# A change to a kernel

A Trainium2 kernel in Tile. Each change is traced through the code before it is run; then its result is given, and at the end why.

## The inputs

From the reference program:

~~~python
D_MODEL = 1024
BATCH = 1
SEQ = 2048
DEPTH = 1
DEC_BATCH = 8
DEC_SEQ = 8
PAST_LEN = 16384
PAGE_SIZE = 128
D_MIX = 2 * D_MODEL
W_POOL = D_MIX // 2
W_LRU = D_MIX - W_POOL
POOL_WINDOWS = (2, 4, 8, 16)
N_POOL_GROUPS = 4
POOL_GROUP = W_POOL // N_POOL_GROUPS
POOL_BUF = 15
LRU_HEADS = 8
LRU_HEAD_DIM = W_LRU // LRU_HEADS
CONV_WIDTH = 4
CONV_BUF = CONV_WIDTH - 1
LRU_C = 8.0
NORM_EPS = 1e-6
D_IN = 2 * W_POOL + 2 * W_LRU
kernel_name = "hymba_pool_rglru_decoder_step"
_drawn_inputs = setup_inputs
def setup_inputs(seed: int = 0) -> dict:
    key = jax.random.key(seed)
    ks = jax.random.split(key, 20)
    f32 = jnp.float32
    a0 = jax.random.uniform(ks[15], (DEPTH, W_LRU), f32, 0.9, 0.999)
    a_base = a0 ** (1.0 / LRU_C)
    return {
        "x_prompt": jax.random.normal(ks[0], (BATCH, SEQ, D_MODEL), f32),
        "x_sample": jax.random.normal(ks[1], (DEC_BATCH, DEC_SEQ, D_MODEL), f32),
        "state_pool": jax.random.normal(ks[2], (DEPTH, DEC_BATCH, POOL_BUF, W_POOL), f32),
        "state_conv": jax.random.normal(ks[3], (DEPTH, DEC_BATCH, CONV_BUF, W_LRU), f32),
        "state_lru": 0.5 * jax.random.normal(ks[4], (DEPTH, DEC_BATCH, W_LRU), f32),
        "norm_pre": 1.0 + 0.1 * jax.random.normal(ks[5], (DEPTH, D_MODEL), f32),
        "norm_post": 1.0 + 0.1 * jax.random.normal(ks[6], (DEPTH, D_MODEL), f32),
        "w_in": jax.random.normal(ks[7], (DEPTH, D_MODEL, D_IN), f32) * D_MODEL ** -0.5,
        "pool_w": jax.random.normal(ks[8], (DEPTH, N_POOL_GROUPS, POOL_GROUP, POOL_GROUP), f32) * POOL_GROUP ** -0.5,
        "pool_scale": 1.0 + 0.1 * jax.random.normal(ks[9], (DEPTH, W_POOL), f32),
        "conv_w": jax.random.normal(ks[10], (DEPTH, CONV_WIDTH, W_LRU), f32) * CONV_WIDTH ** -0.5,
        "conv_b": 0.02 * jax.random.normal(ks[11], (DEPTH, W_LRU), f32),
        "lru_wa": jax.random.normal(ks[12], (DEPTH, LRU_HEADS, LRU_HEAD_DIM, LRU_HEAD_DIM), f32) * LRU_HEAD_DIM ** -0.5,
        "lru_ba": 0.02 * jax.random.normal(ks[13], (DEPTH, W_LRU), f32),
        "lru_wx": jax.random.normal(ks[14], (DEPTH, LRU_HEADS, LRU_HEAD_DIM, LRU_HEAD_DIM), f32) * LRU_HEAD_DIM ** -0.5,
        "lru_bx": 0.02 * jax.random.normal(ks[16], (DEPTH, W_LRU), f32),
        "lru_lam": jnp.log(a_base) - jnp.log1p(-a_base),
        "w_out": jax.random.normal(ks[17], (DEPTH, D_MIX, D_MODEL), f32) * D_MIX ** -0.5,
    }
def setup_inputs(seed=0):
    import zlib
    import numpy as np
    out = dict(_drawn_inputs(seed))
    spreads = {}
    factors = {'lru_ba': 8.0, 'lru_bx': 7.673}
    for name, (base, spread) in spreads.items():
        noise = np.random.default_rng([zlib.crc32(name.encode()), seed]).standard_normal(out[name].shape)
        drawn = base * np.exp(spread * noise) if base else spread * noise
        out[name] = __import__('jax').numpy.asarray(drawn.astype(out[name].dtype))
    for name, factor in factors.items():
        out[name] = (out[name] * factor).astype(out[name].dtype)
    return out
~~~

## The kernel

This version passes the check below. Parts that the changes do not touch are left out, as marked.

~~~python
import math
from contextlib import ExitStack
import numpy as np
import concourse.bass as bass
import concourse.tile as tile
from concourse import mybir
from concourse._compat import with_exitstack
F32 = mybir.dt.float32
F32R = mybir.dt.float32r
I32 = mybir.dt.int32
AF = mybir.ActivationFunctionType
ALU = mybir.AluOpType
P = 128
D = 1024
KT = D // P
T_P = 2048
N_S, S_S = 8, 8
T_ALL = T_P + N_S * S_S
CW = 426
CHUNKS = [(s, min(s + CW, T_ALL)) for s in range(0, T_ALL, CW)]
NCH = len(CHUNKS)
LAST = NCH - 1
XO = 16
XR = [(s - (XO if e == T_ALL else 0), e) for s, e in CHUNKS]
assert all(b - a <= CW for a, b in XR)
PW = T_P - CHUNKS[LAST][0]
PB = 15
CB = 3
SP_ST = PB + S_S
SC_ST = CB + S_S
W_LRU_LAST = PW + N_S * SC_ST
TW = max(PB + CW, W_LRU_LAST, 512)
EW = max(PB + CW, PB + PW + N_S * SP_ST, 512)
NG = 4
WINDOWS = (2, 4, 8, 16)
NH = 8
NBLK = 16
EPS = 1e-6
LOG2E = 1.4426950408889634
LN2_HI = 0.693359375
LN2_LO = -2.12194440e-4
ROUND = 12582912.0
PIECE = 512
C_SCALE, C_CW, C_CB, C_BA, C_BX, C_LAM, C_NP = 0, 8, 40, 48, 56, 64, 72
N_PAR = 80
WIN_LATE = (3,)
T3, T1, T2, T4 = range(4)
# ... lines 48 to 56 stand in the diff
N_TT = (T_ALL + P - 1) // P
@with_exitstack
def hymba_kernel(
    ctx: ExitStack,
    tc: tile.TileContext,
    xt: bass.AP,
    x: bass.AP,
    w_in: bass.AP,
    w_pair: bass.AP,
    w_pt: bass.AP,
    pool_w: bass.AP,
    lru_w: bass.AP,
    w_out: bass.AP,
    par: bass.AP,
    norm_post: bass.AP,
    st_pool: bass.AP,
    st_conv: bass.AP,
    st_lru: bass.AP,
    y: bass.AP,
    o_pool: bass.AP,
    o_conv: bass.AP,
    o_lru: bass.AP,
):
    nc = tc.nc
    sb = ctx.enter_context(tc.tile_pool(name="sb", bufs=1))
    ps = ctx.enter_context(tc.tile_pool(name="ps", bufs=4, space=bass.MemoryType.PSUM))
    def t_tile(name, dtype=F32):
        return sb.tile([P, TW], dtype, tag="t", bufs=T_BUFS, name=name)
    def e_tile(name):
        return sb.tile([P, EW], F32, tag="e", bufs=E_BUFS, name=name)
    def raw_tile(name):
        return sb.tile([P, 512], F32, tag="raw", bufs=RAW_BUFS, name=name)
    def half_tile(name, dtype=F32R):
        return sb.tile([P, 2, 4 * P], dtype, tag="whl", bufs=8, name=name)
    def z_psum(name):
        return ps.tile([P, 512], F32, tag="z", bufs=4, name=name)
    def s_psum(name):
        return ps.tile([P, 512], F32, tag="s", bufs=4, name=name)
    def split(hi, lo, src, hi_eng, lo_eng):
        if hi_eng is nc.scalar:
            hi_eng.copy(out=hi, in_=src)
        else:
            hi_eng.tensor_copy(out=hi, in_=src)
# ... lines 100 to 120 left out
    def softplus4():
        lam = parT[:, C_LAM:C_LAM + NH]
        V = nc.vector
# ... lines 124 to 126 left out
        V.tensor_scalar(out=m, in0=lam, scalar1=-1.0, scalar2=0.0, op0=ALU.mult, op1=ALU.max)
        V.scalar_tensor_tensor(out=z, in0=lam, scalar=-1.0, in1=lam, op0=ALU.mult, op1=ALU.max)
        V.tensor_scalar(out=n, in0=z, scalar1=LOG2E, scalar2=126.0, op0=ALU.mult, op1=ALU.min)
        V.tensor_scalar(out=n, in0=n, scalar1=ROUND, scalar2=-ROUND, op0=ALU.add, op1=ALU.add)
        V.scalar_tensor_tensor(out=r, in0=n, scalar=LN2_HI, in1=z, op0=ALU.mult, op1=ALU.subtract)
        V.scalar_tensor_tensor(out=r, in0=n, scalar=LN2_LO, in1=r, op0=ALU.mult, op1=ALU.add)
        V.tensor_scalar(out=r, in0=r, scalar1=-1.0, scalar2=None, op0=ALU.max)
        V.tensor_scalar(out=q, in0=r, scalar1=1.0 / math.factorial(8), scalar2=None, op0=ALU.mult)
        for i in range(7, 0, -1):
            V.scalar_tensor_tensor(out=q, in0=q, scalar=1.0 / math.factorial(i), in1=r, op0=ALU.add, op1=ALU.mult)
        V.tensor_scalar(out=n, in0=n, scalar1=-1.0, scalar2=127.0, op0=ALU.mult, op1=ALU.add)
        V.tensor_copy(out=n8, in_=n)
        V.tensor_scalar(out=n8, in0=n8, scalar1=23, scalar2=None, op0=ALU.logical_shift_left)
        V.scalar_tensor_tensor(out=e, in0=q, scalar=1.0, in1=n8.bitcast(F32), op0=ALU.add, op1=ALU.mult)
        V.tensor_scalar(out=q, in0=e, scalar1=2.0, scalar2=None, op0=ALU.add)
        V.reciprocal(out=q, in_=q)
        V.tensor_tensor(out=e, in0=e, in1=q, op=ALU.mult)
        V.tensor_tensor(out=r, in0=e, in1=e, op=ALU.mult)
        V.tensor_scalar(out=q, in0=r, scalar1=1.0 / 15, scalar2=None, op0=ALU.mult)
        for i in range(6, 0, -1):
            V.scalar_tensor_tensor(out=q, in0=q, scalar=1.0 / (2 * i + 1), in1=r, op0=ALU.add, op1=ALU.mult)
        V.scalar_tensor_tensor(out=q, in0=q, scalar=1.0, in1=e, op0=ALU.add, op1=ALU.mult)
        V.scalar_tensor_tensor(out=q, in0=q, scalar=2.0, in1=m, op0=ALU.mult, op1=ALU.add)
        V.tensor_scalar(out=lam4, in0=q, scalar1=4.0, scalar2=None, op0=ALU.mult)
    mixed = tc.dram_tile([P, NBLK, T_ALL], F32, name="mixed")
    def load_w(blk):
        t = []
        for h in range(2):
            r = raw_tile(f"wr{blk}_{h}")
            nc.sync.dma_start(out=r, in_=w_in[blk, :, 512 * h:512 * (h + 1)])
            t.append(half_tile(f"w{blk}_{h}"))
            split(t[h][:, 0, :], t[h][:, 1, :], r, nc.scalar, nc.gpsimd)
        return t
    def load_small(src, n, name):
        r = raw_tile(name + "r")
        nc.sync.dma_start(out=r[:, :n], in_=src)
        return split_small(r, n, name)
    def split_small(r, n, name):
        t = sb.tile([P, 2, 512], F32R, tag="sw", bufs=1, name=name)
        split(t[:, 0, :n], t[:, 1, :n], r[:, :n], nc.scalar, nc.gpsimd)
        return t
    wtd = tc.dram_tile([P, 4, KT, PIECE], F32, name="wtd")
    s2d = tc.dram_tile([P, N_PAIR, 2, PIECE], F32, name="s2d")
    def tp_tile(name):
        return sb.tile([P, 512], F32, tag="tp", bufs=4, name=name)
    def half_slot(name, dtype):
        return sb.tile([P, KT * CW], dtype, tag="xn", bufs=2 * NCH, name=name)
    xn = [None] * NCH
    xraw = [None] * NCH
    def load_x(c, k0, k1):
        lo, hi = XR[c]
        W = hi - lo
        if xraw[c] is None:
            xraw[c] = half_slot(f"xr{c}", F32)
        dst = xraw[c][:, k0 * W:k1 * W].rearrange("p (k t) -> p k t", t=W)
        return nc.sync.dma_start(out=dst, in_=xt[:, k0:k1, lo:hi])
    def x_part(c, k):
        lo, hi = XR[c]
        W = hi - lo
        if xraw[c] is not None:
            return xraw[c][:, k * W:(k + 1) * W]
        t = raw_tile(f"x{c}_{k}")[:, :W]
        nc.sync.dma_start(out=t, in_=xt[:, k, lo:hi])
        return t
    tok = sb.tile([P, 3, N_TT], F32, name="tok")
    nc.vector.memset(tok, 1.0)
    rs = sb.tile([P, 2, N_TT], F32R, name="rs")
    tok_box = {}
    def load_tok(i, slot, pos):
        lo, hi = i * P, min((i + 1) * P, T_ALL)
        t = tok_box[i] = slot[:hi - lo, pos * D:(pos + 1) * D]
        nc.sync.dma_start(out=t, in_=x[lo:hi, :])
# ... lines 199 to 204 stand in the diff
        V.tensor_scalar(out=ms, in0=ms, scalar1=1.0 / D, scalar2=EPS, op0=ALU.mult, op1=ALU.add)
        nc.scalar.activation(out=r, in_=ms, func=AF.Ln)
        nc.scalar.activation(out=r, in_=r, func=AF.Exp, scale=-0.5)
        V.tensor_tensor(out=u, in0=ms, in1=r, op=ALU.mult)
        V.scalar_tensor_tensor(out=u, in0=u, scalar=-0.5, in1=r, op0=ALU.mult, op1=ALU.mult)
        V.scalar_tensor_tensor(out=r, in0=u, scalar=1.5, in1=r, op0=ALU.add, op1=ALU.mult)
        V.tensor_copy(out=rs[:, 0, i0:i1], in_=r)
        V.tensor_tensor(out=rs[:, 1, i0:i1], in0=r, in1=rs[:, 0, i0:i1].bitcast(F32), op=ALU.subtract)
    def r_parts(c):
        lo, hi = XR[c]
        for i in range(lo // P, (hi - 1) // P + 1):
            n = min(P, T_ALL - i * P)
            yield i, n, max(lo, i * P), min(hi, i * P + n)
    def r_rows(c):
        lo, hi = XR[c]
        R = s_psum(f"r{c}")[:, :hi - lo]
        for i, n, a, b in r_parts(c):
            for h in range(2):
# ... lines 223 to 229 stand in the diff
        los = []
        def lo():
# ... lines 232 to 238 stand in the diff
            n = 1 if xraw[c] is None or (c == 1 and k < 2) else 2
            if n == 1 or k % 2:
                k0 = k + 1 - n
                if n == 2:
                    src = xraw[c][:, k0 * W:(k + 1) * W]
                p = slice(k0 * W, (k + 1) * W)
                nc.scalar.copy(out=xn[c][0][:, p], in_=src)
                lo()
                los.append((p, src))
                for j in squares.get(k, ()):
                    tok_square(j)
                    if j in reload:
                        i, slot, pos = reload[j]
                        load_tok(i, slots[slot], pos)
        lo()
        return last
    def lo_part(c, p, src, eng):
        eng.tensor_tensor(out=xn[c][1][:, p], in0=src, in1=xn[c][0][:, p].bitcast(F32), op=ALU.subtract)
    def w_k(w, k):
        if len(w) == 2:
            return (w[k // 4][:, i, (k % 4) * P:(k % 4 + 1) * P] for i in range(2))
        o = k % 2 * 256 + w[4] * P
        return (w[k // 2][:, i, o:o + P] for i in range(2))
    def z_k(out, w, c, k, ext=False):
        W = XR[c][1] - XR[c][0]
        o = 0 if ext or c < LAST else XO
        wh, wl = w_k(w, k)
        xh, xl = (xn[c][i][:, k * W + o:(k + 1) * W] for i in range(2))
        nc.tensor.matmul(out, lhsT=wh, rhs=xh, start=(k == 0), stop=False)
        nc.tensor.matmul(out, lhsT=wh, rhs=xl, start=False, stop=False)
        nc.tensor.matmul(out, lhsT=wl, rhs=xh, start=False, stop=(k == KT - 1))
    def z_matmul(w, c, name, ext=False):
        lo, hi = XR[c] if ext else CHUNKS[c]
        out = z_psum(name)[:, :hi - lo]
        for k in range(KT):
            z_k(out, w, c, k, ext)
        return out
    def mm3(out, terms):
        n = len(terms)
        for i, (wh, wl, ah, al) in enumerate(terms):
            nc.tensor.matmul(out, lhsT=wh, rhs=ah, start=(i == 0), stop=False)
            nc.tensor.matmul(out, lhsT=wh, rhs=al, start=False, stop=False)
            nc.tensor.matmul(out, lhsT=wl, rhs=ah, start=False, stop=(i == n - 1))
# ... lines 282 to 284 left out
        return sb.tile([P, 16], F32, tag="hist", bufs=4, name=name)
    def pool_evac(blk, j, c, Z, hist, rs):
# ... lines 287 to 290 left out
        elif hist is not None:
# ... lines 292 to 294 left out
        elif c < LAST:
# ... lines 296 to 314 left out
    def pool_window(blk, g, c, E):
# ... lines 316 to 319 left out
        while sh < w:
            dst = (t_tile if g == 0 and c < LAST else e_tile)(f"s{blk}_{c}_{sh}")
            last = 2 * sh == w
            first = PB if last else 2 * sh - 1
            nc.vector.tensor_tensor(
                out=dst[:, first:L], in0=src[:, first:L], in1=src[:, first - sh:L - sh], op=ALU.add
# ... lines 326 to 357 left out
    def pool_mm(g, c, ds, sgs, pw):
        Ys = []
        for j in range(2):
# ... lines 361 to 364 left out
            Ys.append(Y)
        return Ys
    def pool_out(g, c, sgs, Ys):
        lo, hi = CHUNKS[c]
        for j in range(2):
# ... lines 370 to 372 left out
            stores.append(nc.sync.dma_start(out=mixed[:, blk, lo:hi], in_=sgs[j]))
# ... lines 374 to 379 left out
        l = sb.tile([P, 512], F32R, tag="raw", bufs=RAW_BUFS, name=f"wtl{g}_{q}")
# ... lines 381 to 393 left out
    def w_combos():
        for k in range(KT):
            r = {}
            for i, j in ((0, 0), (1, 1), (0, 1), (1, 0)):
                r[i, j] = tp_tile(f"wo{k}_{i}{j}")
# ... lines 399 to 416 left out
    def pool_direct(g, c, ds, sgs):
        lo, hi = CHUNKS[c]
        for j in range(2):
# ... lines 420 to 422 left out
            stores.append(nc.sync.dma_start(out=mixed[:, blk, lo:hi], in_=sgs[j]))
    def pool_tail(g, c, ds, sgs, pw):
        pool_out(g, c, sgs, pool_mm(g, c, ds, sgs, pw))
    def conv_stage(b, c, U, hist):
# ... lines 427 to 443 left out
        xs = e_tile(f"xs{b}_{c}")[:, :n]
        nc.scalar.activation(
            out=xs, in_=U if c < LAST else E[:, CB:CB + n], func=AF.Identity,
            scale=col(C_CW + 8 * CB, b), bias=col(C_CB, b))
        for k in range(CB):
            nc.vector.scalar_tensor_tensor(
                out=xs, in0=E[:, k:k + n], scalar=col(C_CW + 8 * k, b), in1=xs, op0=ALU.mult, op1=ALU.add)
# ... lines 451 to 458 left out
        return nh, xs
    def conv_split(b, c, xs):
        n = xs.shape[-1]
        xh = t_tile(f"xh{b}_{c}", F32R)[:, :n]
        xl = t_tile(f"xl{b}_{c}", F32R)[:, :n]
        split(xh, xl, xs, nc.scalar, nc.gpsimd)
        return xh, xl
    def gate_matmuls(b, c, xh, xl):
        lw = lws[:, :, 256 * (b % 2):256 * (b % 2) + 256]
        n = xh.shape[-1]
        R = s_psum(f"r{b}_{c}")[:, :n]
        I = s_psum(f"i{b}_{c}")[:, :n]
# ... lines 471 to 473 left out
    def lru_gates(b, c, xs, R, I):
        n = xs.shape[-1]
# ... lines 476 to 482 left out
        nc.gpsimd.tensor_tensor(out=gi, in0=gi, in1=xs, op=ALU.mult)
        return r, gi, v
    def lru_scan(b, c, r, gi, v, prev_h):
# ... lines 486 to 494 left out
        nc.vector.tensor_tensor_scan(
            out=h, data0=v, data1=gi, initial=0.0 if c == 0 else prev_h, op0=ALU.mult, op1=ALU.add)
# ... lines 497 to 502 left out
        lo, hi = CHUNKS[c]
# ... lines 504 to 508 left out
            nc.gpsimd.tensor_copy(
                out=ol[:, b, 1:].rearrange("p (s t) -> p s t", t=1), in_=seq8(h, PW, SC_ST, SC_ST - 1, 1))
            nc.gpsimd.tensor_tensor(out=sg[:, :PW], in0=sg[:, :PW], in1=h[:, :PW], op=ALU.mult)
            s3 = sg[:, PW:W].rearrange("p (s t) -> p s t", t=S_S)
            nc.gpsimd.tensor_tensor(out=s3, in0=s3, in1=seq8(h, PW, SC_ST, CB, S_S), op=ALU.mult)
    def lru_store(s):
        b, c = STEPS[s]
        lo, hi = CHUNKS[c]
        nc.sync.dma_start(out=mixed[:, 8 + b, lo:hi], in_=S[s]["sg"])
    V, G, A = nc.vector, nc.gpsimd, nc.scalar
    wA, wB = ([half_tile(f"w{n}{q}") for q in range(4)] for n in "AB")
    wraw = [[raw_tile(f"wr{i}{q}") if (i + q) % 2 == 0 else tp_tile(f"wr{i}{q}") for q in range(4)] for i in range(2)]
    def load_wq(i, q, eng=nc.sync):
        eng.dma_start(out=wraw[i][q], in_=w_pair[i, q])
    def wq_hi(i, q, eng):
        (eng.copy if eng is A else eng.tensor_copy)(out=(wA, wB)[i][q][:, 0, :], in_=wraw[i][q])
    def wq_lo(i, q, eng):
        w = (wA, wB)[i][q]
        eng.tensor_tensor(out=w[:, 1, :], in0=wraw[i][q], in1=w[:, 0, :].bitcast(F32), op=ALU.subtract)
    def x_hi(k):
        A.activation(out=xn[0][0][:, k * CW:(k + 1) * CW], in_=x_part(0, k), func=AF.Copy, scale=col(C_NP, k))
    def x_lo(k):
        p = slice(k * CW, (k + 1) * CW)
        V.scalar_tensor_tensor(out=xn[0][1][:, p], in0=x_part(0, k), scalar=col(C_NP, k),
                               in1=xn[0][0][:, p].bitcast(F32), op0=ALU.mult, op1=ALU.subtract)
    xn[0] = half_slot("xh0", F32R), half_slot("xl0", F32R)
    slots = [half_slot(f"tok{i}", F32) for i in range(3)]
    r0 = sb.tile([P, LATE], F32, tag="late", bufs=1, name="r0")[:, :CW]
    Z0 = [z_psum(n)[:, :CW] for n in ("v0_0", "v1_0", "g0_0", "g1_0")]
    prevE0, ds0 = [None, None], []
    with tc.manual_schedule():
        nc.sync.dma_start(out=parT, in_=par)
        load_x(0, 0, 1)
        load_wq(0, 0)
        load_x(0, 1, 2)
        load_wq(1, 0)
        for q in range(1, 4):
            if q == 3:
                for i in (3, 4):
                    load_tok(i, slots[0], i % 3)
            for k in range(2 * q, 2 * q + 2):
                load_x(0, k, k + 1)
            load_wq(0, q)
            if q == 3:
# ... lines 553 to 561 stand in the diff
            for _ in range(n):
                nc.tensor.matmul(warm, lhsT=ones, rhs=ones, start=True, stop=True)
        ones_mm(N_WARM)
        x_hi(0)
        wq_hi(0, 0, V)
        x_lo(0)
        wq_lo(0, 0, V)
        x_hi(1)
        x_lo(1)
        wq_hi(1, 0, A)
        wq_lo(1, 0, V)
        for q in range(1, 4):
            if q == 3:
                tok_square(3)
                tok_square(4)
            for k in range(2 * q, 2 * q + 2):
                x_hi(k)
                x_lo(k)
            wq_hi(0, q, V)
            wq_lo(0, q, V)
            if q == 3:
                tok_square(5)
                tok_square(6)
            wq_hi(1, q, A if q < 3 else V)
            wq_lo(1, q, V)
# ... lines 587 to 593 stand in the diff
            for i in range(2):
                for k in range(2 * q, 2 * q + 2):
                    if n == R1_AT:
                        r1 = r_rows(1)
                    for j in range(2):
                        z_k(Z0[2 * i + j], (wA, wB)[i] + [j], 0, k)
# ... lines 600 to 608 stand in the diff
            A.copy(out=r0, in_=R0)
            for j in range(2):
                E, prevE0[j] = pool_evac(j, j, 0, Z0[j], None, r0)
                Es.append(E)
            for j in range(2):
                V.tensor_tensor(out=sgs0[j], in0=Z0[2 + j], in1=r0, op=ALU.mult)
        pend = (0, 0, ds0, sgs0, pw0)
        todo_silu = [(sg, sg) for sg in sgs0]
        prev = prevE0
        LO_ENGS = {2: [V], 3: [V, G, V, G], 4: [V, G]}
        for c in range(1, NCH):
            n = c + 1 if c < LAST else None
            W = CHUNKS[c][1] - CHUNKS[c][0]
            Z = [(s_psum if c == 1 else z_psum)(f"v{j}_{c}")[:, :W] for j in range(2)]
            E, ds, sgs = [None, None], [], []
            def evac(j):
                E[j], prev[j] = pool_evac(j, j, c, Z[j], prev[j], None)
            def gate(j, at=None, then=None, ps_tile=z_psum):
                Zg = ps_tile(f"g{j}_{c}")[:, :W]
                for k in range(KT):
                    if k == at:
                        then()
                    z_k(Zg, wB + [j], c, k)
                sgs.append(t_tile(f"sg{j}_{c}")[:, :W])
                return sgs[j], Zg
            def silus():
                for sg, Zg in todo_silu:
                    A.activation(out=sg, in_=Zg, func=AF.Silu)
            if c == 1:
                for k in range(KT):
                    for j in range(2):
                        z_k(Z[j], wA + [j], c, k)
# ... lines 641 to 656 stand in the diff
            else:
                for k in range(KT):
                    z_k(Z[0], wA + [0], c, k)
                    if k == R_AT and n:
# ... lines 661 to 683 stand in the diff
            pool_out(0, c - 1, pend[3], Ys)
            if c == LAST:
                Ys = pool_mm(0, c, ds, sgs, pw0)
                pw = load_pw(1)
                hr = [fold_load(1, 0)]
            if c > 1:
# ... lines 690 to 696 stand in the diff
                pool_out(0, c, sgs, Ys)
            pend = (0, c, ds, sgs, pw0)
    for q in range(1, 4):
        fold_q(1, q, pw)
    for j in range(2):
        load_in(wB[2 * j:2 * j + 2], 10 + j)
    combos = w_combos()
    for g in range(1, NG):
        prevE = [None, None]
        for c in range(NCH):
            with tc.issue_after(stores[-1].ins):
                for _ in range(3):
                    next(combos, None)
            W = CHUNKS[c][1] - CHUNKS[c][0]
            ds, sgs = [], []
            def values():
                for j in range(2):
                    blk = 2 * g + j
                    Z = z_matmul(wA[2 * j:2 * j + 2] if c == LAST else wA + [j], c, f"v{blk}_{c}", c == LAST)
                    if c == LAST and g + 1 == NG:
                        wv.append(load_w(16 + 8 * j))
                    E, prevE[j] = pool_evac(blk, j, c, Z, prevE[j], None)
                    ds.append(pool_window(blk, g, c, E))
            def gate_blocks(js=(0, 1)):
                for j in js:
                    blk = 2 * g + j
                    Z = z_matmul(wB[2 * j:2 * j + 2], c, f"g{blk}_{c}")
                    if c == LAST and g + 1 < NG:
                        load_in(wB[2 * j:2 * j + 2], blk + 10)
                    sg = t_tile(f"sg{blk}_{c}")[:, :W]
                    nc.scalar.activation(out=sg, in_=Z, func=AF.Silu)
                    sgs.append(sg)
            if c == 0 and g > 1:
                pool_tail(*pend)
                pw = load_pw(g)
                for j in range(2):
                    gate_blocks((j,))
                    for q in range(2 * j, 2 * j + 2):
                        fold_q(g, q, pw)
                values()
            else:
                wv = []
                values()
# ... lines 740 to 755 left out
    with tc.issue_after(last.ins):
        softplus4()
    TILES = [(s, min(s + P, T_ALL)) for s in range(0, T_ALL, P)]
    SHORT = len(TILES) - 1
    def w_job(blk, h, box):
# ... lines 761 to 764 left out
        def work(r, lo_eng):
            t = half_tile(f"w{blk}_{h}")
            box.setdefault(blk, []).append(t)
# ... lines 768 to 780 left out
    for b in range(NH):
        js = [[], [], [], [], []]
        if b == 0:
            js[0].append(gate_w_job(0))
        if b + 1 < NH:
            js[0].append(gate_w_job(b + 1))
            js[1].append(w_job(17 + b, 0, w_box))
            js[2].append(w_job(17 + b, 1, w_box))
# ... lines 789 to 791 left out
    def run_jobs(js, engs):
        rs = [j[0]() for j in js]
        for i, (j, r) in enumerate(zip(js, rs)):
            j[1](r, engs[i % len(engs)])
    wslots, acc_t = {}, []
    def region(r, k, i):
        p = r * KT + k
# ... lines 799 to 819 left out
    def acc(i):
        while len(acc_t) <= i:
            j = len(acc_t)
            if j < 2 * ACC_SLOT:
# ... lines 824 to 826 left out
                acc_t.append(acc_slot[0][:, o:o + PIECE])
            else:
                acc_t.append(t_tile(f"ac{j}")[:, :PIECE])
        return acc_t[i]
    ACC_SLOT = KT * CW // PIECE
    acc_slot = [None]
    def stage(name, e):
        return (raw_tile, tp_tile)[e](name)
    def load_a(i, q, e):
        lo, hi = TILES[i]
# ... lines 837 to 841 left out
        return sb.tile([P, 2, 512], dtype, tag="fg", bufs=1, name=name)
# ... lines 843 to 848 left out
    def product(bank, a, r, start, stop, c0=0, c1=PIECE):
        for k in range(KT):
            ah, al = (a[k // 4][:, i, (k % 4) * P:(k % 4 + 1) * P] for i in range(2))
            wh, wl = (region(r, k, i)[:, c0:c1] for i in range(2))
            out = bank[:, c0:c1]
            nc.tensor.matmul(out, lhsT=ah, rhs=wh, start=start and k == 0, stop=False)
            nc.tensor.matmul(out, lhsT=ah, rhs=wl, start=False, stop=False)
            nc.tensor.matmul(out, lhsT=al, rhs=wh, start=False, stop=stop and k == KT - 1)
    def product_short(bank, a, r):
        for k in range(KT):
            ah = a[k // 4][:, (k % 4) * P:(k % 4 + 1) * P]
            for i in range(2):
                nc.tensor.matmul(bank, lhsT=ah, rhs=region(r, k, i), start=(k == 0 and i == 0),
                                 stop=(k == KT - 1 and i == 1))
    A = {}
    raws = {}
    bank = {}
    n_bank = [0]
    def new_bank(name):
        n_bank[0] += 1
        return (z_psum, s_psum)[n_bank[0] % 2](name)
# ... lines 870 to 875 left out
    def prep_s3(g):
        A["p7", g] = []
        for e in range(2):
            r11, r21 = raws["b", g][e]
            tt(r21, r11, r21)
            A["p7", g].append(split_a(f"s3_{g}_{e}", r21))
    def p1_mm(g):
        bank["a", g] = new_bank(f"p1_{g}")
        product(bank["a", g], A["p1", g], 0, True, True)
    def p1_out(g):
        nc.scalar.copy(out=acc(g), in_=bank["a", g])
    def p1(g):
        p1_mm(g)
        p1_out(g)
    def p7(g):
        b = new_bank(f"p7_{g}")
        product(b, A["p7", g], 1, True, True)
        tt(acc(N_PAIR + g), b, acc(g), ALU.add)
    def short_a(q):
        lo, hi = TILES[SHORT]
        n = hi - lo
        ts = []
        for e in range(2):
            t = t_tile(f"as{q}_{e}", F32R)[:, :PIECE]
            ts.append(t)
            r = stage(f"as{q}_{e}", e).rearrange("p (b t) -> p b t", t=P)[:, :, :n]
            b0 = 8 * q + 4 * e
            nc.sync.dma_start(out=r, in_=mixed[:, b0:b0 + 4, lo:hi])
            h3 = t.rearrange("p (b t) -> p b t", t=P)
            split(h3[:, :, :n], h3[:, :, n:2 * n], r, nc.scalar, nc.vector)
        return ts
    rr = {}
    def load_2(g):
        for q, i, key in ((0, 2 * g, "x"), (0, 2 * g + 1, "y"), (1, 2 * g + 1, "z")):
            rr[key, g] = [load_a(i, q, e) for e in range(2)]
    def prep_s2(g):
        A["p6", g] = []
        for e in range(2):
            x1, y1, z1 = (rr[key, g][e] for key in "xyz")
            tt(y1, y1, z1, ALU.add)
            tt(x1, y1, x1)
            A["p6", g].append(split_a(f"s2_{g}_{e}", x1))
            nc.sync.dma_start(out=s2d[:, g, e, :], in_=x1)
    def prep_22(g):
        A["p4", g] = [split_a(f"a22_{g}_{e}", rr["z", g][e]) for e in range(2)]
    def prep_s1(g):
        A["p5", g] = [split_a(f"s1_{g}_{e}", rr["y", g][e]) for e in range(2)]
    def p6(g):
        b = new_bank(f"p6_{g}")
        product(b, A["p6", g], 2, True, True)
        tt(acc(2 * N_PAIR + g % 2), b, acc(g), ALU.add)
        tt(acc(N_PAIR + g), b, acc(N_PAIR + g), ALU.add)
    def p4(g):
# ... lines 929 to 934 stand in the diff
        lo, hi = TILES[i]
        xs = []
        for h in range(2):
            xr = e_tile(f"xr{i}_{h}")[:hi - lo, :PIECE]
            nc.sync.dma_start(out=xr, in_=x[lo:hi, h * PIECE:(h + 1) * PIECE])
            xs.append(xr)
        return xs
    def square(o, junk, st, g):
        nc.scalar.activation(out=junk, in_=o, func=AF.Square, accum_out=st[:, g:g + 1])
    def rsqrt_cols(st, n_sq):
        V = nc.vector
        ms, r, u = st[:, 5:6], st[:, 6:7], st[:, 7:8]
        V.tensor_scalar(out=ms, in0=st[:, 0:1], scalar1=1.0 / D, scalar2=EPS, op0=ALU.mult, op1=ALU.add)
        for g in range(1, n_sq):
            V.scalar_tensor_tensor(out=ms, in0=st[:, g:g + 1], scalar=1.0 / D, in1=ms, op0=ALU.mult, op1=ALU.add)
        nc.scalar.activation(out=r, in_=ms, func=AF.Sqrt)
        V.tensor_scalar(out=u, in0=ms, scalar1=-0.5, scalar2=None, op0=ALU.mult)
        V.reciprocal(out=r, in_=r)
        V.tensor_scalar(out=u, in0=u, scalar1=r, scalar2=r, op0=ALU.mult, op1=ALU.mult)
        V.tensor_scalar(out=r, in0=u, scalar1=1.5, scalar2=r, op0=ALU.add, op1=ALU.mult)
        return r
    def finish(i, os, r, xs):
        lo, hi = TILES[i]
        n = hi - lo
        add_eng = nc.vector if i == 2 * N_PAIR - 4 else nc.gpsimd
        for h in range(2):
            nc.vector.scalar_tensor_tensor(
# ... lines 962 to 980 stand in the diff
        for e in range(2):
            r = stage(f"s2r{g}_{e}", e)
            nc.sync.dma_start(out=r, in_=s2d[:, g, e, :])
            rr["s", g].append(r)
    def prep_12(g):
        A["p2", g] = [split_a(f"a12_{g}_{e}", rr["w", g][e]) for e in range(2)]
    def prep_s4(g):
        A["p3", g] = []
        for e in range(2):
            s2 = rr["s", g][e]
            tt(s2, rr["w", g][e], s2)
            A["p3", g].append(split_a(f"s4_{g}_{e}", s2))
    R21, R22 = 2, 1
    def p2(g):
        b = bank["d", g] = new_bank(f"p2_{g}")
        product(b, A["p2", g], R21, True, True)
        tt(acc(g), b, acc(g), ALU.add)
    def p3(g):
        b = bank["e", g] = new_bank(f"p3_{g}")
        product(b, A["p3", g], R22, True, True)
        i = 2 * g
        xs = load_res(i)
        st = stats(i)
        c11, c12 = acc(g), acc(N_PAIR + g)
        square(c11, bank["d", g], st, 0)
        tt(c12, b, c12, ALU.add)
        square(c12, b, st, 1)
        finish(i, [c11, c12], rsqrt_cols(st, 2), xs)
    def p3_last(g):
        V = nc.vector
        i = 2 * g
        lo, hi = TILES[i]
        H = PIECE // 2
        xs = load_res(i)
        st = stats(i)
        bs = [new_bank(f"p3_{g}_{h}") for h in range(2)]
        c11, c12 = acc(g), acc(N_PAIR + g)
        square(c11, bank["d", g], st, 0)
        ys = [raw_tile(f"y{i}_{h}") for h in range(2)]
        def gain(h, a, o):
            tt(ys[h][:, a], o, gp[:, h * PIECE + a.start:h * PIECE + a.stop], ALU.mult)
        gain(0, slice(0, PIECE), c11)
        halves = [slice(h * H, (h + 1) * H) for h in range(2)]
        for h, a in enumerate(halves):
            product(bs[h], A["p3", g], R22, True, True, a.start, a.stop)
        for h, a in enumerate(halves):
            tt(c12[:, a], bs[h][:, a], c12[:, a], ALU.add)
            square(c12[:, a], bs[h][:, a], st, 1 + h)
            if h == 0:
                gain(1, a, c12[:, a])
        ms = rsqrt_cols
        r = rsqrt_cols(st, 3)
        gain(1, halves[1], c12[:, halves[1]])
        for h in range(2):
            V.scalar_tensor_tensor(out=ys[h], in0=ys[h], scalar=r, in1=xs[h], op0=ALU.mult, op1=ALU.add)
            nc.sync.dma_start(out=y[lo:hi, h * PIECE:(h + 1) * PIECE], in_=ys[h])
    S_ = {}
    def short_1():
        S_["fg"] = fg_tile("fg", F32)
        b = new_bank("s1")
        product_short(b, S_["a1"], 0)
        nc.scalar.copy(out=S_["fg"][:, 0, :], in_=b)
    def short_2():
        b = new_bank("s2")
        product_short(b, S_["a1"], 0)
        f, g = (S_["fg"][:, i, :] for i in range(2))
        tt(g, b, f, ALU.add)
    def short_3(h):
        b = new_bank(f"s3{h}")
        product_short(b, S_["a2"], (R21, R22)[h])
        f = S_["fg"][:, h, :]
        tt(f, b, f, ALU.add)
    def short_out():
        lo, hi = TILES[SHORT]
        n = hi - lo
        xs = load_res(SHORT)
        st = stats(SHORT, n)
        os = []
        for h in range(2):
# ... lines 1060 to 1062 left out
            tt(f[:n, :], f[:n, :], dn[:n, :], ALU.add)
            square(f[:n, :], dn[:n, :], st, h)
            os.append(f[:n, :])
        finish(SHORT, os, rsqrt_cols(st, 2), xs)
    early_w = {1: (0, 1, 2), 2: (3, 4), 3: (5, 6), 4: (7,)}
    held = []
    def early(c, part):
# ... lines 1070 to 1073 left out
        elif part == 1:
            for k, src in held:
                w_split(0, k, src)
        elif c == 3:
            prep_11(0, fg_tile)
        elif c == 4:
# ... lines 1080 to 1089 left out
    def gate_sg(s):
# ... lines 1091 to 1093 left out
        nc.scalar.activation(out=sg, in_=S[s]["G"], func=AF.Sigmoid)
        S[s]["sg"] = sg
    def gate_sg_mul(s):
        nc.vector.tensor_tensor(out=S[s]["sg"], in0=S[s]["sg"], in1=S[s]["G"], op=ALU.mult)
# ... lines 1098 to 1100 left out
    def gates(s):
        b, c = STEPS[s]
        t = S[s]
        R, I = gate_matmuls(b, c, *t["x"])
        t["rgv"] = lru_gates(b, c, t["xs"], R, I)
    lws = None
    V, G = nc.vector, nc.gpsimd
# ... lines 1108 to 1110 left out
    with tc.manual_schedule():
        for s, (b, c) in enumerate(STEPS):
# ... lines 1113 to 1135 left out
            t["nh_u"], t["xs"] = conv_stage(b, c, U, S[s - 1]["nh_u"] if c else None)
# ... lines 1137 to 1139 left out
            t["x"] = conv_split(b, c, t["xs"])
            t["G"] = z_matmul(w_box[24 + b], c, f"lg{b}_{c}")
# ... lines 1142 to 1154 left out
        tail_scan(n - 3)
        gate_sg(n - 1)
        gate_sg_mul(n - 1)
        tail_out(n - 3)
        lru_store(n - 3)
        prep_11(2)
        load_11(4)
        recip(n - 1)
        p1_out(0)
        prep_11(3)
        for k in range(2):
            w_split(1, k, t3[k])
        t3 += [w_load(T3, k) for k in range(2, 4)]
        p1_mm(2)
        tail_scan(n - 2)
        tail_out(n - 2)
        lru_store(n - 2)
        sqrt(n - 1)
        p1_out(1)
        prep_11(4)
        load_s3(0)
        p1_mm(3)
        tail_scan(n - 1)
        tail_out(n - 1)
        for k in range(2, 4):
            w_split(1, k, t3[k])
        t3 += [w_load(T3, k) for k in range(4, 6)]
        prep_s3(0)
        p1_out(2)
        lru_store(n - 1)
        p1_mm(4)
        for k in range(4, 6):
            w_split(1, k, t3[k])
        load_region(1, T3, 6, 8)
        p1_out(3)
    gp = sb.tile([P, D], F32, tag="sw", bufs=1, name="gp")
    nc.sync.dma_start(out=gp, in_=norm_post)
    nc.sync.dma_start(out=o_conv, in_=oc)
    nc.sync.dma_start(out=o_lru, in_=ol)
    p1_out(4)
    order = [("p7", 0)]
    for g in range(5, N_PAIR):
        order += [("p1", g), ("p7", g - 4)]
# ... lines 1198 to 1204 stand in the diff
            for h in (g, g + 1):
                order += [("p6", h), ("p4", h), ("p5", h)]
                preps += [("p6", h), ("p4", h), ("p5", h)]
    tail = [("p2", 0), ("p2", 1), ("p3", 0)]
    for g in range(2, N_PAIR):
        tail += [("p2", g), ("p3", g - 1)]
    tail[-2:] = tail[:-3:-1]
    tail.append(("p3", N_PAIR - 1))
    order += tail
    preps += tail
    prep = {"p1": prep_11, "p7": prep_s3, "p6": prep_s2, "p4": prep_22, "p5": prep_s1, "p2": prep_12, "p3": prep_s4}
    mms = {"p1": p1, "p7": p7, "p6": p6, "p4": p4, "p5": p5, "p2": p2, "p3": p3}
    n_prep = 0
    loads = {"p1": load_11, "p7": load_s3, "p6": load_2, "p2": load_4}
    for i, (n, g) in enumerate(order):
        while n_prep < len(preps) and n_prep - i < 3:
            kind, pg = preps[n_prep]
            if kind in loads:
                loads[kind](pg)
            prep[kind](pg)
            n_prep += 1
        if (n, g) == ("p3", N_PAIR - 1):
            p3_last(g)
        else:
            mms[n](g)
        if (n, g) == ("p7", 0):
            S_["a1"] = short_a(0)
            load_region(2, T2, 0, 4)
        elif (n, g) == ("p7", 1):
            short_1()
            load_region(2, T2, 4, 8)
        elif (n, g) == ("p1", N_PAIR - 1):
            load_region(0, T1, 0, 8)
        elif (n, g) == ("p7", N_PAIR - 1):
            load_region(1, T4, 0, 8)
        elif (n, g) == ("p6", 0):
            short_2()
        elif (n, g) == ("p5", N_PAIR - 1):
            S_["a2"] = short_a(1)
        elif (n, g) == ("p6", N_PAIR - 1):
            load_region(2, "b21", 0, 8)
        elif (n, g) == ("p4", N_PAIR - 1):
            load_region(1, "b22", 0, 8)
        elif (n, g) == ("p3", 0):
# ... lines 1249 to 1254 left out
_OUTS = [
    ((T_ALL, D), "float32"),
# ... lines 1257 to 1260 left out
def _lay_out(inp):
    f = {k: np.asarray(v) for k, v in inp.items()}
    x = np.concatenate([f["x_prompt"].reshape(T_P, D), f["x_sample"].reshape(N_S * S_S, D)], axis=0)
    xt = x.T.reshape(KT, P, T_ALL).transpose(1, 0, 2)
    w_in = f["w_in"][0].reshape(KT, P, 32, P).transpose(2, 1, 0, 3).reshape(32, P, KT * P)
# ... lines 1266 to 1281 left out
def kernel(**inputs):
# ... lines 1283 to 1287 left out
    for name, a in _lay_out(inputs).items():
        a = np.ascontiguousarray(a)
        arrays[f"in_{name}"] = a
        args.append(nc.dram_tensor(f"in_{name}", a.shape, mybir.dt.from_np(a.dtype), kind="ExternalInput").ap())
    for i, (shape, dtype) in enumerate(_OUTS):
        args.append(nc.dram_tensor(f"out_{i}", shape, mybir.dt.from_np(np.dtype(dtype)), kind="ExternalOutput").ap())
# ... lines 1294 to 1305 left out
~~~

## The check

Each version is built for the chip and then run in the instruction-level simulator with its race detector on. The run must end, and the outputs must be finite and agree with the reference within bounds. A version can fail by a data race, a semaphore race, a deadlock, NaN or inf, wrong values, a read of memory that it has not written, or a refusal by the build. The simulator fills memory that was never written with NaN and refuses most reads of bytes that still belong to an earlier tile. Tile gives a tile its slot at its first write; tiles of one tag take their slots in the order in which the code first writes them, while other ready work may be reordered; a deadlock over slots is found when the kernel is built. The race detector takes semaphore waits and drains, with what follows from them, as order. Queue order serves between TensorE's matmuls and transposes, except in the row-tile case below; on another engine it does not order a compute instruction's write after an earlier compute instruction's read, whatever the distance. It also counts as data races, when nothing orders them, two engines on one PSUM bank and 32-partition quadrant, reads included; two matmuls from different row tiles of one tiling mode into one bank and quadrant; and two Pool instructions in which different Q7 cores both read or both write the same 16 partitions, the cores being counted from each operand's start partition. A wait on an engine's compute instruction covers its earlier compute instructions. Most reads of SBUF or PSUM bytes last written under another tensor's name are refused, padding included.

## Change 1, to the kernel above

~~~diff
--- before.py
+++ after.py
@@ -48,9 +48,9 @@
 PER_SLOT = KT * CW // (2 * PIECE)
 N_PAIR = T_P // (2 * P)
 LATE = 544
-R1_AT = 15
-R0_AT = 2
-R2_AT = 4
+R1_AT = 13
+R0_AT = 1
+R2_AT = 0
 N_WARM = 8
 N_FILL = 2
 R_AT = 7
@@ -199,6 +199,16 @@
     def tok_square(i):
         t = tok_box[i]
         nc.scalar.activation(out=t, in_=t, func=AF.Square, accum_out=tok[:t.shape[0], 0, i:i + 1])
+    def load_tok_halves(i):
+        lo, hi = i * P, min((i + 1) * P, T_ALL)
+        tok_box[i] = []
+        for h in range(2):
+            t = tp_tile(f"tok{i}_{h}")[:hi - lo]
+            nc.sync.dma_start(out=t, in_=x[lo:hi, 512 * h:512 * (h + 1)])
+            tok_box[i].append(t)
+    def tok_square_halves(i):
+        for h, t in enumerate(tok_box[i]):
+            nc.scalar.activation(out=t, in_=t, func=AF.Square, accum_out=tok[:t.shape[0], h, i:i + 1])
     def tok_rsqrt(i0, i1):
         V = nc.vector
         ms, u, r = (tok[:, i, i0:i1] for i in range(3))
@@ -223,7 +233,7 @@
                 nc.tensor.matmul(R[:, a - lo:b - lo], lhsT=rs[:n, h, i:i + 1].to_broadcast([n, P]),
                                  rhs=ident[:n, a - i * P:b - i * P], start=h == 0, stop=h == 1)
         return R
-    def normalise(c, r, lo_engs, squares={}, reload={}):
+    def normalise(c, r, lo_engs, squares={}, reload={}, ks=range(KT)):
         W = XR[c][1] - XR[c][0]
         if xn[c] is None:
             xn[c] = half_slot(f"xh{c}", F32R), half_slot(f"xl{c}", F32R)
@@ -232,7 +242,7 @@
             if los:
                 p, src = los.pop(0)
                 lo_part(c, p, src, lo_engs[p.start // W * len(lo_engs) // KT])
-        for k in range(KT):
+        for k in ks:
             src = x_part(c, k)
             last = nc.vector.scalar_tensor_tensor(
                 out=src, in0=src, scalar=col(C_NP, k), in1=r, op0=ALU.mult, op1=ALU.mult)
@@ -553,9 +563,10 @@
                 load_tok(5, slots[0], 2)
                 load_tok(6, slots[1], 0)
             load_wq(1, q)
-        for k in range(0, KT, 2):
-            load_x(1, k, k + 2)
+        load_x(1, 0, 2)
         for n, i in enumerate((0, 1, 2, 7, 8)):
+            if n < 3:
+                load_x(1, 2 * n + 2, 2 * n + 4)
             load_tok(i, slots[(n + 4) // 3], (n + 4) % 3)
         warm = s_psum("warm")[:, :P]
         def ones_mm(n):
@@ -587,7 +598,7 @@
         load_tok(9, slots[1], 0)
         pw0r = raw_tile("pw0r")
         nc.sync.dma_start(out=pw0r, in_=pool_w[0])
-        load_x(2, 0, 8)
+        pw0 = split_small(pw0r, 512, "pw0")
         tok_rsqrt(3, 7)
         n = 0
         for q in range(4):
@@ -600,9 +611,18 @@
                     if n < 2:
                         ones_mm(N_FILL)
                     n += 1
-        normalise(1, r1, [V], {1: (0,), 3: (1,), 5: (2,), 7: (7,)}, {0: (10, 1, 1), 1: (11, 1, 2), 2: (12, 2, 0)})
+        tok_square(0)
+        load_tok(10, slots[1], 1)
+        normalise(1, r1, [V], {1: (1,), 3: (2,), 5: (7,), 7: (8,)}, {1: (11, 1, 2), 2: (12, 2, 0)})
+        load_x(2, 0, 8)
+        load_tok(13, slots[2], 1)
+        load_tok(14, slots[2], 2)
         tok_rsqrt(0, 3)
-        pw0 = split_small(pw0r, 512, "pw0")
+        tok_square(9)
+        tok_rsqrt(7, 10)
+        for i in (15, 16):
+            load_tok_halves(i)
+        load_x(3, 0, KT)
         Es, sgs0 = [], [t_tile(f"sg{j}_0")[:, :CW] for j in range(2)]
         def first_evac():
             R0 = r_rows(0)
@@ -641,16 +661,10 @@
                 Zg = [gate(0, R0_AT, first_evac, s_psum)]
                 for j in range(2):
                     evac(j)
-                load_tok(13, slots[2], 1)
-                for i in range(8, 10):
-                    tok_square(i)
-                load_tok(14, slots[2], 2)
-                load_x(3, 0, KT)
-                tok_rsqrt(7, 10)
                 tok_square(10)
+                tok_square(11)
                 for j in range(2):
                     ds0.append(pool_window(j, 0, 0, Es[j]))
-                tok_square(11)
                 r2 = []
                 Zg.append(gate(1, R2_AT, lambda: r2.append(r_rows(2))))
                 r = r2[0]
@@ -661,23 +675,23 @@
                         r = r_rows(n)
                 evac(0)
                 silus()
-                if c == 2:
-                    for i in range(14, 17):
-                        tok_square(i)
-                    tok_rsqrt(14, 17)
                 if n and c not in WIN_LATE:
                     ds.append(pool_window(0, 0, c, E[0]))
                 for k in range(KT):
                     z_k(Z[1], wA + [1], c, k)
                 evac(1)
+                if c == 3:
+                    normalise(0, r0, [G], ks=range(4, 6))
             Ys = pool_mm(*pend)
             if c > 1:
                 Zg = [gate(0)]
             if n:
-                last = normalise(n, r, LO_ENGS[n], {1: (12,), 3: (13,)} if c == 1 else {},
-                                 {12: (15, 2, 0), 13: (16, 2, 1)})
+                last = normalise(n, r, LO_ENGS[n], {1: (12,), 3: (13,), 5: (14,)} if c == 1 else {})
             if c == 1:
-                tok_rsqrt(10, 14)
+                for i in (15, 16):
+                    tok_square_halves(i)
+                V.tensor_tensor(out=tok[:, 0, 15:17], in0=tok[:, 0, 15:17], in1=tok[:, 1, 15:17], op=ALU.add)
+                tok_rsqrt(10, 17)
                 silus()
             while len(ds) < 2:
                 ds.append(pool_window(len(ds), 0, c, E[len(ds)]))
@@ -690,7 +704,9 @@
                 Zg.append(gate(1))
             todo_silu = Zg
             if c == 2:
-                normalise(0, r0, [G])
+                normalise(0, r0, [G], ks=range(0, 4))
+            if c == 3:
+                normalise(0, r0, [G], ks=range(6, KT))
             if c == LAST:
                 silus()
                 fold_mm(1, 0, hr[0], pw)
@@ -929,6 +945,8 @@
         b = bank["c", g] = new_bank(f"p4_{g}")
         product(b, A["p4", g], 1, True, True)
         tt(acc(2 * N_PAIR + 2 + g % 2), b, acc(N_PAIR + g), ALU.add)
+        if g in FIVE_AHEAD:
+            p45_out(g)
     def stats(i, n=P):
         return sb.tile([P, 8], F32, tag="st", bufs=3, name=f"st{i}")[:n]
     def load_res(i):
@@ -962,19 +980,24 @@
                 out=os[h], in0=os[h], scalar=r, in1=gp[:n, h * PIECE:(h + 1) * PIECE], op0=ALU.mult, op1=ALU.mult)
             tt(xs[h], os[h], xs[h], ALU.add, add_eng)
             nc.sync.dma_start(out=y[lo:hi, h * PIECE:(h + 1) * PIECE], in_=xs[h])
+    FIVE_AHEAD = (0, 1)
     def p5(g):
-        b = new_bank(f"p5_{g}")
+        b = bank["f", g] = new_bank(f"p5_{g}")
         product(b, A["p5", g], 0, True, True)
         i = 2 * g + 1
-        xs = load_res(i)
-        st = stats(i)
+        rr["res", g] = load_res(i)
+        rr["st", g] = stats(i)
+        if g not in FIVE_AHEAD:
+            p45_out(g)
+    def p45_out(g):
+        b, st = bank["f", g], rr["st", g]
         u2, c21, c22 = (acc(2 * N_PAIR + j) for j in (g % 2, 2 + g % 2, 4))
         u3 = acc(N_PAIR + g)
         square(c21, bank["c", g], st, 0)
         tt(c22, b, u3, ALU.add)
         tt(u3, b, u2, ALU.add)
         square(c22, b, st, 1)
-        finish(i, [c21, c22], rsqrt_cols(st, 2), xs)
+        finish(2 * g + 1, [c21, c22], rsqrt_cols(st, 2), rr["res", g])
     def load_4(g):
         rr["w", g] = [load_a(2 * g, 1, e) for e in range(2)]
         rr["s", g] = []
@@ -1198,7 +1221,10 @@
     order += [("p7", g) for g in range(N_PAIR - 4, N_PAIR)]
     preps = [("p1", 5), ("p7", 1)] + order[3:]
     for g in range(0, N_PAIR, 2):
-        if g in (0, N_PAIR - 2):
+        if g == 0:
+            order += [("p6", 0), ("p6", 1), ("p5", 0), ("p4", 0), ("p5", 1), ("p4", 1)]
+            preps += [("p6", 0), ("p5", 0), ("p6", 1), ("p4", 0), ("p5", 1), ("p4", 1)]
+        elif g == N_PAIR - 2:
             order += [("p6", g), ("p6", g + 1), ("p4", g), ("p5", g), ("p4", g + 1), ("p5", g + 1)]
             preps += [("p6", g), ("p4", g), ("p6", g + 1), ("p5", g), ("p4", g + 1), ("p5", g + 1)]
         else:
~~~

### Trace

**Step 1. Hunks in diff order.**
- Constants: `R1_AT` 13, `R0_AT` 1, `R2_AT` 0. They move the `r_rows` matmuls (PSUM tag "s").
- `load_tok_halves`, `tok_square_halves`: token tiles 15 and 16 go through tag "tp" (4 slots). The half sums go to `tok[:, 0/1, 15:17]`.
- `normalise` gains `ks`, so one chunk can be normalised in parts (`xraw[c]`, `xn[c]`, tag "xn").
- Load order: chunk 1 is interleaved with token tiles.
- `pw0` is split earlier (tags "raw", "sw").
- After the first matmuls: `tok_square(0)`, reload of 10, `load_x(2)` after `normalise(1)`, 13, 14, `tok_rsqrt(7, 10)`, halves, `load_x(3)`.
- c == 1: squares 10, 11, then 12 to 14 inside `normalise(2)`, the halves, one add, `tok_rsqrt(10, 17)`.
- Chunk 0's renormalisation is cut in three: ks 0..3 at c == 2, 4..5 at c == 3 before `pool_mm`, 6..7 at c == 3 near the end.
- Tail: `p45_out`, `FIVE_AHEAD`, new order for g == 0.

**Step 2. Token slots.**
Each slot holds 3 tiles. Slot 0 holds 3, 4, 5. Slot 1 holds 6, 0, 1, and then 9, 10, 11. Slot 2 holds 2, 7, 8, and then 12, 13, 14.
Is any position reloaded before its square is issued? Tile 10 (slot 1, pos 1) follows `tok_square(0)`. Tile 11 follows `tok_square(1)` at k = 1, and 12 follows `tok_square(2)` at k = 3. Tiles 13 and 14 follow squares 7 and 8 (k = 5, 7). The order holds, and Tile's waits cover the reuse.

**Step 3. Statistics before `r_rows`.**
Chunk 1 (426..852) needs tiles 3..6: `tok_rsqrt(3, 7)` precedes. Chunk 0 needs 0..3: `tok_rsqrt(0, 3)` precedes. Chunk 2 (852..1278) needs 6..9: `tok_rsqrt(7, 10)` now precedes the c == 1 loop. Chunks 3 and 4 need 9..16: `tok_rsqrt(10, 17)` comes in c == 1, before `R_AT` of c == 2. All are written first.

**Step 4. Half sums.**
`tok[:, 1, 15:17]` is also the scratch row `u`. Does an earlier `tok_rsqrt` write columns 15 and 16 of it? The earlier calls cover 0..9 only. The add reads both rows before `tok_rsqrt(10, 17)` overwrites row 1. Tile 16 has 64 rows; the other rows hold 1.0 from `nc.vector.memset(tok, 1.0)`, so they sum to 2.0 and stay finite. `r_rows` takes only `[:n]`. This closes.

**Step 5. Tag "tp".**
`wraw` puts its (i+q) odd entries into four "tp" tiles, all consumed by `wq_lo` before the halves load. Four half tiles then fit in the four slots, and their only readers are the squares in c == 1.

**Step 6. PSUM tag "s".**
First writes run warm, r1, v0_1, v1_1, g0_1, r0, r2. With 4 slots, g0_1 takes warm's, r0 takes r1's (read by `normalise(1)`), and r2 takes r0's, released by the copy in `first_evac` before `evac(0)` releases v0_1's. `evac(0)` is issued before `gate(1, R2_AT, ...)`, so `R2_AT = 0` waits only on issued work. g1_1 is a "z" tile and needs a bank of Z0, released by `first_evac`, which is earlier too.

**Step 7. Tag "xn", counted by first write.**
`range(0, 2112, 426)` gives 0, 426, 852, 1278, 1704, so NCH = 5 and the tag has 10 slots.
First writes in code order: xr0, tok0, tok1, xr1, tok2, xh0, xl0 (7), xh1, xl1 (9), xr2 (10), xr3 (11), xh2, xl2 (13), xh3, xl3 (15), xh4, xl4 (17).
- xr3 takes tok0's slot, dead after `tok_square(5)`.
- xh2 and xl2 take those of xr1 (dead after `normalise(1)`) and tok1 (dead after `tok_square(11)`, issued earlier in c == 1).
- xh3 and xl3 take those of tok2 (dead after `tok_square(14)`) and xr2 (dead after `normalise(2)`).

**Step 8. xh4 and xl4.**
At c = 3, n = 4. `normalise(4, ...)` finds `xn[4]` None and creates xh4 and xl4. `xraw[4]` is None, since `load_x` runs only for 0..3, so the raw parts come from tag "raw".
Live at that point are xh0..xh3 and xl0..xl3 (8), kept for the z matmuls of groups 1 to 3. The ninth slot is xr3's, dead after `normalise(3)` in c == 2; xh4 takes it. The tenth is xr0.
Is xr0 dead? In the version before, `if c == 2: normalise(0, r0, [G])` finished all eight parts before c == 3. Now c == 2 does 0..3, and c == 3 does 4..5 before `Ys = pool_mm(*pend)`. Parts 6..7 stand in `if c == 3: normalise(0, r0, [G], ks=range(6, KT))`, after `last = normalise(n, r, LO_ENGS[n], ...)`. Those parts read and write `src = x_part(0, k)`, a slice of xr0. Therefore xr0 is live when xl4 is first written.

**Step 9. Can xl4 wait for it?**
In `normalise(4)`, each part has `n == 1`. At k = 0 the copy writes xh4; at k = 1 `lo()` issues `lo_part` for part 0, the first write of xl4. Its engine index is 0 * 2 // 8 = 0, so it is V.
That Vector instruction needs a slot, and the only one to come free is xr0's. Its release needs the `nc.vector.scalar_tensor_tensor` on parts 6 and 7 of xr0, later on the same Vector queue, and the Scalar copy and Pool `lo_part` after it. The Vector queue is strict FIFO by the Trainium skill's TensorE page, so the later instruction cannot pass the earlier.
Could scheduling lift parts 6..7 ahead? The loop lies inside `with tc.manual_schedule():`, whose name and hand-placed order point to code order. Under code order the cycle is closed.

**Step 10. Could another "xn" slot be free?**
tok0, tok1, tok2, xr1, xr2 and xr3 have all been handed on in steps 7 and 8. xh0 and xl0 are still being filled by the same late parts. None remains.

**Step 11. Tail order.**
`p6` for g = 0, 1 writes u2 at acc(2N+0) and acc(2N+1), distinct. `p5` sets `bank["f", g]` before `p4` reads it through `p45_out`, and `bank["c", g]` is set in `p4` itself. c21 uses 2 + g % 2, also distinct. For g outside `FIVE_AHEAD`, `p4` precedes `p5`, as it did. `preps` stays ahead: p5(0) is prepared second and p6(1) third. No fault shows here.

**Step 12. Weighing.**
The statistics, the banks and the tail order close. The "xn" tag does not: 17 first writes on 10 slots, and xl4 needs xr0's slot while xr0's last users come later in code. Such a cycle over slots should be found at build time, before any value is computed. The one doubt is whether ready work could be lifted past the blocked write. The forecast is a deadlock.

Verdict before the run: it deadlocks (chance of passing: 7 in 100).

### Result

The version deadlocked.

~~~text
DeadlockException: Deadlock detected!
Tile x4_4_945 (needed by I-946, InstDMACopy from kernel.py::189) is waiting for a slot of tag 'raw' of pool 'sb' (bufs=4); all of that tag's slots are held by x4_0_926, x4_1_930, x4_2_935, x4_3_940.
Tile xl4_925 (needed by I-934, InstTensorTensor from kernel.py::266) is waiting for a slot of tag 'xn' of pool 'sb' (bufs=10); all of that tag's slots are held by xh0_114, xh1_328, xh2_568, xh3_745, xh4_924, xl0_115, xl1_329, xl2_569, xl3_746, xr0_127.
If the tiles on a line above must be live at the same time, raise bufs= for their tag or give some of them another tag.
  line 1320, in kernel: with tile.TileContext(nc, schedule_with_timeline_sim=True) as tc:
~~~

## Trying a fix

Steps 8 and 9 found this. The `xn` line is their cycle: ten holders, `xr0_127` the only one due for release, `xl4_925` refused at I-934. The `raw` line follows: `x4_0_926` to `x4_3_940` fill four slots because part 0's subtraction cannot run, so `x4_4_945` waits.

~~~diff
--- before.py
+++ after.py
@@ -686,4 +686,6 @@
             if c > 1:
                 Zg = [gate(0)]
+            if c == 3:
+                normalise(0, r0, [G], ks=range(6, KT))
             if n:
                 last = normalise(n, r, LO_ENGS[n], {1: (12,), 3: (13,), 5: (14,)} if c == 1 else {})
@@ -706,6 +708,4 @@
             if c == 2:
                 normalise(0, r0, [G], ks=range(0, 4))
-            if c == 3:
-                normalise(0, r0, [G], ks=range(6, KT))
             if c == LAST:
                 silus()
~~~

Parts 6 and 7 of chunk 0 now precede `normalise(4)`, so every use of `xr0` is issued before `xl4` claims its slot; the `raw` tiles then drain too. The three-way split stays, and no tile is added. Chunk 0's old values were read by earlier matmuls. The remaining risk is the reordered tail, where `p5` holds a bank and residual tiles until `p4`, with `E_BUFS` unseen. A pass is likely. Chance of passing: 86 in 100.

The patched version passed the check.

The run confirms that issuing parts 6 and 7 ahead of `normalise(4)` cures the fault; it was not run on a chip. The forecast's worry about the reordered tail did not come true. The three calls stay, but the last one gives up its late place after `gate(1)`. Directly after the call with `ks=range(4, 6)` should serve as well by the same order. No hunk was tested alone.

## Why change 1 failed

A tile's slot is claimed at its first write and returned only after the last use of the tile that holds it. A first write that waits for a slot must therefore not hold up the uses that the slot's release needs, as it does when they stand behind it on its engine's queue in an order that `tc.manual_schedule()` fixes. Here the first write of `xl4` and the scaling of parts 6 and 7 are both Vector instructions, and the write came first. The claim at first write is among the check's terms; the return after the last use is how Tile releases a tile. Before the change, all eight parts of chunk 0 ran at c == 2, so xr0 was done with before chunk 4 claimed anything.

On a chip. The build stops while the instructions are being ordered, so no program exists and nothing reaches a chip.

The trace in hindsight. Steps 7 to 9 decided the case, and the message and the patched version's pass bear them out. The result also settles the doubt of steps 9 and 12: the build did not lift parts 6 and 7 past the blocked write. The trace did not mention that the "raw" tag would fill behind that write. Step 6 took the release of v0_1 from `pool_evac`, whose body is partly left out, and step 9 inferred code order from the name `manual_schedule()` and the hand-placed order.

To carry over. When an in-place pass over a tile is split and part of it moved later, list the holders of its tag at each first write in between, and check that none of the tile's remaining uses has to wait for the write that needs its slot, for example through data or, under `tc.manual_schedule()`, behind it on one engine's queue.
